# A change to a kernel

A Trainium2 kernel in Tile. Each change is traced through the code before it is run; then its result is given, and at the end why.

## The inputs

From the reference program:

~~~python
D_MODEL = 1024
BATCH = 1
SEQ = 512
DEPTH = 2
ATT_HEADS = 8
ATT_KV_HEADS = 2
HEAD_DIM = 64
IDX_HEADS = 8
IDX_DIM = 64
TOPK_MAX = 256
Q_BLOCK = 128
ROPE_THETA = 10000.0
RWKV_HEADS = 4
RWKV_HEAD = 64
RWKV_DECAY_LORA = 32
RWKV_A_LORA = 32
RWKV_MV_LORA = 32
RWKV_GATE_LORA = 64
RWKV_GN_EPS = 64e-5
GDN_HEADS = 4
GDN_HEAD = 64
GDN_CONV = 4
GDN_CHUNK = 64
D_FF = 2816
NORM_EPS = 1e-6
ATT_W = ATT_HEADS * HEAD_DIM
KV_W = ATT_KV_HEADS * HEAD_DIM
RWKV_W = RWKV_HEADS * RWKV_HEAD
GDN_W = GDN_HEADS * GDN_HEAD
MIX_W = ATT_W + RWKV_W + GDN_W
ATT_SPLITS = (ATT_W, KV_W, KV_W, IDX_HEADS * IDX_DIM, IDX_DIM, IDX_HEADS)
RWKV_SPLITS = (RWKV_W, RWKV_W, RWKV_W, RWKV_DECAY_LORA, RWKV_A_LORA, RWKV_GATE_LORA)
GDN_SPLITS = (GDN_W, GDN_W, GDN_W, GDN_W, GDN_HEADS, GDN_HEADS)
RWKV_IN = sum(RWKV_SPLITS)
GROUP_SPLITS = (sum(ATT_SPLITS), RWKV_IN, sum(GDN_SPLITS))
IN_W = sum(GROUP_SPLITS)
GRID_W = 64
CTX_LEN = 256
N_EVEN = (DEPTH + 1) // 2
N_ODD = DEPTH // 2
def setup_inputs(seed=0):
    out = dict(first_inputs(seed))
    for name, value in second_inputs(seed + 1).items():
        if name != "x":
            out[name + "_2"] = value
    return out
def setup_inputs(seed=0):
    import zlib
    import numpy as np
    out = dict(_drawn_inputs(seed))
    spreads = {}
    factors = {'att_q_norm': 8.0,
     'att_k_norm': 8.0,
     'rwkv_a0': 3.08,
     'rwkv_gn_w': 5.625,
     'rwkv_gn_b': 5.206,
     'rwkv_v0': 8.0,
     'rwkv_v_down': 7.233,
     'rwkv_v_up': 7.099,
     'gdn_o_norm': 4.679,
     'ctx_2': 6.401,
     'ada_b_2': 2.751,
     'norm1_g_2': 2.783,
     'norm2_g_2': 4.311,
     'q_norm_g_2': 8.0,
     'kv_norm_g_2': 8.0,
     'q_gain_2': 8.0,
     'k_gain_2': 8.0}
    for name, (base, spread) in spreads.items():
        noise = np.random.default_rng([zlib.crc32(name.encode()), seed]).standard_normal(out[name].shape)
        drawn = base * np.exp(spread * noise) if base else spread * noise
        out[name] = __import__('jax').numpy.asarray(drawn.astype(out[name].dtype))
    for name, factor in factors.items():
        out[name] = (out[name] * factor).astype(out[name].dtype)
    return out
~~~

## The kernel

This version passes the check below. Parts that the changes do not touch are left out, as marked.

~~~python
from contextlib import ExitStack, contextmanager
import math
import numpy as np
import concourse.bass as bass
import concourse.tile as tile
from concourse import mybir
from concourse._compat import with_exitstack
F32 = mybir.dt.float32
F32R = mybir.dt.float32r
I32 = mybir.dt.int32
BF16 = mybir.dt.bfloat16
AF = mybir.ActivationFunctionType
ALU = mybir.AluOpType
AX = mybir.AxisListType
D = 1024
T = 512
F = 2816
KD = D // 128
NF = F // 128
SL = 1024
EPS = 1e-6
DEC = math.exp(-0.5)
BIG = 1e30
SEL = -3e38
BUFS = {"xs": 16, "x": 8, "w": 4, "c": 17, "a": 17, "g": 12}
BANKS = {"pj": 2, "c": 2, "a": 2, "x": 2}
def _const_table():
    i = np.arange(128)
    same = (i[:, None] // 64) == (i[None, :] // 64)
# ... lines 30 to 40 left out
    a2 = np.concatenate([np.tile((p2 // 64).astype(f)[:, None] * inv2, 2), np.tile((p2 % 64).astype(f)[:, None] * inv2, 2)], 1).astype(f)
    sg2 = np.tile(np.repeat([-1.0, 1.0], 8), 2).astype(f)
# ... lines 43 to 52 left out
_CT = _const_table()
_CO = {}
# ... lines 55 to 58 left out
_CN = _o
_PF = [("ffn_norm0", 8), ("ffn_norm1", 8), ("mix_norm", 8), ("mu", 7), ("w0", 2), ("a0", 2), ("k_k", 2), ("k_a", 2),
       ("r_k", 2), ("gn_w", 2), ("gn_b", 2), ("v0", 2), ("conv", 24), ("o_norm", 1),
       ("q_norm", 64), ("k_norm", 64), ("a_log", 4), ("dt_bias", 4)]
_PO = {}
# ... lines 64 to 67 left out
_PN = _o
_QF = [("norm1_g0", 8), ("norm1_g1", 8), ("norm2_g0", 8), ("norm2_g1", 8), ("ada_b0", 48), ("ada_b1", 48), ("cc", 16),
       ("q_norm_g", 3), ("kv_norm_g", 2), ("conv_w", 12), ("q_gain", 96), ("k_gain", 96)]
_QO = {}
# ... lines 72 to 75 left out
_QN = _o
def bc(ap, shape):
    return ap.to_broadcast(shape)
class Net:
    def __init__(self, ctx, tc, cst):
        self.ctx, self.tc, self.nc = ctx, tc, tc.nc
        nc = self.nc
        self.xp = ctx.enter_context(tc.tile_pool(name="xp", bufs=1))
        self.sm = ctx.enter_context(tc.tile_pool(name="sm", bufs=2))
        self.fp = ctx.enter_context(tc.tile_pool(name="fp", bufs=1))
        self.wraw = ctx.enter_context(tc.tile_pool(name="wraw", bufs=3))
        self.whi = ctx.enter_context(tc.tile_pool(name="whi", bufs=2))
        self.wlo = ctx.enter_context(tc.tile_pool(name="wlo", bufs=2))
        self.ps = ctx.enter_context(tc.tile_pool(name="ps", bufs=1, space=bass.MemoryType.PSUM))
        self.dr = ctx.enter_context(tc.tile_pool(name="dr", bufs=1, space=bass.MemoryType.DRAM))
        self.cst = self.xp.tile([128, _CN], F32, name="cst")
        self.reset = self.xp.tile([128, T], BF16, name="reset")
        nc.gpsimd.memset(self.reset, 1.0)
        nc.gpsimd.memset(self.reset[:, 0:T:64], 0.0)
        self.uid = 0
        self.tags = ["cag"[i % 3] for i in range(33)] + ["c", "a"] * 5 + ["g"]
        self.tag = "w"
        self.base = 0
        self.next = {}
    def phase(self):
        self.base += 400000
        self.next = {}
        self.tc.cur_priority = self.base
    @contextmanager
    def stream(self, tag, level):
        old, pri = self.tag, self.tc.cur_priority
        key = (tag, level)
        self.tag, self.tc.cur_priority = tag, self.next.get(key, self.base + int(level * 40000))
        yield
        self.next[key] = self.tc.cur_priority
        self.tag, self.tc.cur_priority = old, pri
    def c(self, name):
        o, n = _CO[name]
        return self.cst[:, o:o + n]
    def f(self, name="f", dt=F32, tag=None):
        tag = tag or self.tag
        return self.fp.tile([128, T], dt, tag=tag, name=name, bufs=BUFS[tag])
    def bank(self, name="bank", tag=None):
        tag = tag or {"w": "pj", "g": "x"}.get(self.tag, self.tag)
        return self.ps.tile([128, 512], F32, tag=tag, name=name, bufs=BANKS[tag])
    def s(self, shape, name, bufs=2):
        return self.sm.tile(shape, F32, tag=f"{self.tag}_{name}", name=name, bufs=bufs)
    def slab(self, src, k, n):
        nc = self.nc
        raw = self.wraw.tile([128, SL], F32, tag="wraw", name="wraw")
        hi = self.whi.tile([128, SL], F32R, tag="whi", name="whi")
        lo = self.wlo.tile([128, SL], F32R, tag="wlo", name="wlo")
        nc.sync.dma_start(out=raw[:, :k * n].rearrange("p (k n) -> p k n", k=k), in_=src)
        nc.scalar.copy(out=hi[:, :k * n], in_=raw[:, :k * n])
        nc.vector.tensor_sub(out=lo[:, :k * n], in0=raw[:, :k * n], in1=hi[:, :k * n].bitcast(F32))
        v = lambda t: t[:, :k * n].rearrange("p (k n) -> p k n", k=k)
        return v(hi), v(lo)
    def mm3(self, out, wh, wl, xh, xl, start, stop):
        mm = self.nc.tensor.matmul
        mm(out, lhsT=wh, rhs=xh, start=start, stop=False)
        mm(out, lhsT=wh, rhs=xl, start=False, stop=False)
        mm(out, lhsT=wl, rhs=xh, start=False, stop=stop)
    def split(self, src, hi, lo):
        self.nc.scalar.copy(out=hi, in_=src)
        self.nc.vector.tensor_sub(out=lo, in0=src, in1=hi.bitcast(F32))
    def rsqrt(self, src, n, eps):
        nc = self.nc
        v, y, t = self.s([128, n], f"rsv{n}"), self.s([128, n], f"rsy{n}"), self.s([128, n], f"rst{n}")
        nc.vector.tensor_scalar(out=v, in0=src, scalar1=eps, scalar2=None, op0=ALU.add)
        nc.vector.tensor_scalar(out=y.bitcast(I32), in0=v.bitcast(I32), scalar1=-0.5, scalar2=float(0x5f3759df),
                                op0=ALU.mult, op1=ALU.add)
        for _ in range(3):
            nc.vector.tensor_mul(out=t, in0=y, in1=y)
            nc.vector.scalar_tensor_tensor(out=t, in0=t, scalar=-0.5, in1=v, op0=ALU.mult, op1=ALU.mult)
            nc.vector.scalar_tensor_tensor(out=y, in0=t, scalar=1.5, in1=y, op0=ALU.add, op1=ALU.mult)
        return y
    def split_x(self, x, g, level=0.002):
        nc = self.nc
        hi, lo = [], []
        for k in range(KD):
            hi.append(self.f(f"xh{k}", F32R, "xs"))
            lo.append(self.f(f"xl{k}", F32R, "xs"))
            nc.scalar.activation(out=hi[k], in_=x[k], func=AF.Copy, scale=g[:, k:k + 1])
            nc.vector.scalar_tensor_tensor(out=lo[k], in0=x[k], scalar=g[:, k:k + 1], in1=hi[k].bitcast(F32),
                                           op0=ALU.mult, op1=ALU.subtract)
        with self.stream("w", level):
            rc, r = self.rms(self.sumsq(x), "od", 4, EPS, "a")
        return (hi, lo, r), rc
    def rms(self, acc, ones, nt, eps, tag=None, copy=True):
# ... lines 165 to 169 left out
        rc = self.rsqrt(b[:, 0:2 * nt:2], nt, eps)
# ... lines 171 to 176 left out
        r = self.xp.tile([128, T], F32, tag="rstd", name="rstd", bufs=1)
        nc.vector.tensor_copy(out=r[:, :nt * 128], in_=b[:, :nt * 128])
        return rc, r
    def sumsq(self, xs, w=T):
        nc = self.nc
        acc = None
        for x in xs:
            sq = self.f("sq")
            nc.scalar.activation(out=sq[:, :w], in_=x, func=AF.Square)
            if acc is not None:
                nc.vector.tensor_add(out=sq[:, :w], in0=acc[:, :w], in1=sq[:, :w])
            acc = sq
        return acc
    def split_mod(self, x, G, sh, w=T, tag="xs"):
        nc = self.nc
        _, r = self.rms(self.sumsq(x, w), "od", w // 128, EPS, copy=False)
        per = T // w
        hi, lo = [], []
        for k in range(KD):
            if k % per == 0:
                th, tl = self.f("xh", F32R, tag), self.f("xl", F32R, tag)
            cs = slice((k % per) * w, (k % per + 1) * w)
            hi.append(th[:, cs])
            lo.append(tl[:, cs])
            h = self.f("hm")
            nc.vector.tensor_mul(out=h[:, :w], in0=x[k], in1=r[:, :w])
            for o in (hi[k], h[:, :w]):
                nc.scalar.activation(out=o, in_=h[:, :w], func=AF.Identity, scale=G[:, k:k + 1], bias=sh[:, k:k + 1])
            nc.vector.tensor_sub(out=lo[k], in0=h[:, :w], in1=hi[k].bitcast(F32))
        return hi, lo, None
    def ffn(self, x, xs, wg, wu, wd, scale):
        nc = self.nc
        xh, xl, r = xs
        hh, hl = [], []
        for f0 in range(0, NF, 2):
            tags = ("pj", "pj", "c", "c") if f0 % 4 == 0 else ("a", "a", "x", "x")
            pb = [[self.bank("pg", tags[2 * i + j]) for j in range(2)] for i in range(2)]
            for k0 in range(0, KD, 4):
                for j, w in enumerate((wg, wu)):
                    wh, wl = self.slab(w[k0 * 128:(k0 + 4) * 128, f0 * 128:(f0 + 2) * 128].rearrange("(k p) n -> p k n", p=128), 4, 256)
                    for i in range(2):
                        c = slice(i * 128, (i + 1) * 128)
                        for k in range(4):
                            self.mm3(pb[i][j], wh[:, k, c], wl[:, k, c], xh[k0 + k], xl[k0 + k], k0 + k == 0, k0 + k == KD - 1)
            for i in range(2):
                t1, t2 = self.f("t1"), self.f("t2")
                if r is not None:
                    nc.vector.tensor_mul(out=t1, in0=pb[i][0], in1=r)
                    nc.scalar.activation(out=t1, in_=t1, func=AF.Silu)
                    nc.vector.tensor_mul(out=t2, in0=pb[i][1], in1=r)
                    nc.vector.tensor_mul(out=t2, in0=t1, in1=t2)
                else:
                    nc.scalar.activation(out=t1, in_=pb[i][0], func=AF.Silu)
                    nc.vector.tensor_mul(out=t2, in0=pb[i][1], in1=t1)
                for l in (hh, hl):
                    l.append(self.f("h", F32R, self.tags[len(hh) + len(hl)]))
                self.split(t2, hh[-1], hl[-1])
        self.down(x, hh, hl, wd, list(range(NF)), scale)
    def down(self, x, hh, hl, w, order, scale, first="a"):
        nc = self.nc
        nk = len(order)
        for half in range(2):
            pb = [self.bank(f"pd{d}", t) for d, t in enumerate(("a", "a", "x", "x") if (half == 0) == (first == "a") else ("pj", "pj", "c", "c"))]
            for i0 in range(0, nk, 2):
                f0 = order[i0]
                wh, wl = self.slab(w[f0 * 128:(f0 + 2) * 128, half * 512:(half + 1) * 512]
                                   .rearrange("(k p) n -> p k n", p=128), 2, 512)
                for k, d in [(k, d) for k in range(2) for d in range(4)] if i0 < nk - 2 else [(k, d) for d in range(4) for k in range(2)]:
                    c = slice(d * 128, (d + 1) * 128)
                    self.mm3(pb[d], wh[:, k, c], wl[:, k, c], hh[f0 + k], hl[f0 + k], i0 + k == 0, i0 + k == nk - 1)
            for d in range(4):
                dd = half * 4 + d
                sc = scale if isinstance(scale, float) else scale[:, dd:dd + 1]
                nc.vector.scalar_tensor_tensor(out=x[dd], in0=pb[d], scalar=sc, in1=x[dd],
                                               op0=ALU.mult, op1=ALU.add)
class Mix:
    def __init__(self, net, l, x, par, w_in, lup, v_down, v_up, w_out, vfirst, fill):
        self.n, self.tc, self.nc = net, net.tc, net.nc
        self.l, self.x, self.par, self.w_in, self.vfirst = l, x, par, w_in, vfirst
        nc, n = self.nc, net
        self.sm = net.sm
        (self.xh, self.xl, self.r), self.rc = net.split_x(x, self.p("mix_norm"))
        xd = n.dr.tile([128, KD, T], F32, name=f"xd{l}")
        for k in range(KD):
            nc.sync.dma_start(out=xd[:, k], in_=x[k])
        self.lp = net.xp.tile([128, 256], F32, tag="lp", name="lp")
        nc.scalar.dma_start(out=self.lp, in_=lup)
        if l:
            self.v_down, self.v_up = v_down, v_up
        self.kr = []
        self.y, self.yh, self.yl = [None] * 8, [None] * 8, [None] * 8
        chain = lambda tag="c", level=0: n.stream(tag, level)
        def go(part, tag="c", level=0):
            with n.stream(tag, level):
                next(part, None)
        r0, r1, g0, g1, at = self.rwkv(0), self.rwkv(1), self.gdn(0), self.gdn(1), self.att_in()
        self.misc()
        with chain("x", 1):
            self.index_in()
        with chain():
            self.rwkv_in()
            self.kr.append(self.rwkv_kr(0))
        with chain("a"):
            self.kr.append(self.rwkv_kr(1))
        with chain("x", 1):
            for t in range(1, 4):
                self.index(t)
        go(r0)
        go(r1, "a")
        go(at, "g", 1)
        with chain():
            self.gdn_in()
        go(g0)
        go(r0)
        go(at, "g", 1)
        go(g1, "a")
        go(r1, "a")
        go(g0)
        go(g1, "a")
        go(fill, "w", 4)
        with chain("g", 1):
            self.att(0, "x", "x")
            self.att(1, "x", "x")
        go(g0)
        go(g1, "a")
        go(fill, "w", 4)
        with chain("g", 1):
            self.att(2, "x", "pj")
        go(fill, "w", 4)
        with chain("g", 1):
            self.att(3, "x", "pj")
            self.att_out()
        go(fill, "w", 4)
        with n.stream("c", 1):
            for i in (4, 5, 6, 7):
                self.yh[i], self.yl[i] = n.f("yh", F32R), n.f("yl", F32R)
                n.split(self.y[i], self.yh[i], self.yl[i])
        x[:] = [n.f("x", tag="x") for _ in range(KD)]
        with n.stream("w", 5):
            for k in range(KD):
                nc.sync.dma_start(out=x[k], in_=xd[:, k])
            net.down(x, self.yh, self.yl, w_out, [4, 5, 6, 7, 0, 1, 2, 3], 1.0, "p")
    def p(self, name, j=None):
        o, n = _PO[name]
        return self.par[:, o:o + n] if j is None else self.par[:, o + j:o + j + 1]
    def proj_fm(self, c0, n=128):
        with self.n.stream("w", 2):
            wh, wl = self.n.slab(self.w_in[:, c0:c0 + n].rearrange("(k p) n -> p k n", p=128), KD, n)
            b = self.n.bank("pf")
            for k in range(KD):
                self.n.mm3(b[:n], wh[:, k], wl[:, k], self.xh[k], self.xl[k], k == 0, k == KD - 1)
            P = self.n.f("pz")
            self.nc.vector.tensor_mul(out=P[:n], in0=b[:n], in1=self.r[:n])
        return P
    def proj_tm(self, c0, evac, tiles=range(4)):
        with self.n.stream("w", 2):
            bs = [self.n.bank("pt") for _ in range(2)]
            for kh in range(2):
                wh, wl = self.n.slab(self.w_in[kh * 512:(kh + 1) * 512, c0:c0 + 256].rearrange("(k p) n -> p k n", p=128), 4, 256)
                for j, t in enumerate(tiles):
                    o = bs[j // 2][:, (j % 2) * 256:(j % 2 + 1) * 256]
                    for k in range(4):
                        kk = kh * 4 + k
                        ts = slice(t * 128, (t + 1) * 128)
                        mm = self.nc.tensor.matmul
                        s0 = kh == 0 and k == 0 and j % 2 == 0
                        e0 = kh == 1 and k == 3 and (j % 2 == 1 or j == len(tiles) - 1)
                        mm(o, lhsT=self.xh[kk][:, ts], rhs=wh[:, k], start=s0, stop=False)
                        mm(o, lhsT=self.xh[kk][:, ts], rhs=wl[:, k], start=False, stop=False)
                        mm(o, lhsT=self.xl[kk][:, ts], rhs=wh[:, k], start=False, stop=e0)
            for j, t in enumerate(tiles):
                evac(t, bs[j // 2][:, (j % 2) * 256:(j % 2 + 1) * 256])
    def tr(self, out, in_):
        self.nc.tensor.transpose(out, in_, self.n.c("ident")[:in_.shape[0], :in_.shape[0]])
    def misc(self):
        nc, n = self.nc, self.n
        t = self.proj_fm(0, 80)
        b = n.bank("mxt")
        for i in range(4):
            self.tr(b[:, i * 80:(i + 1) * 80], t[:80, i * 128:(i + 1) * 128])
        self.xt = n.xp.tile([128, 4, 80], F32, tag="xt", name="xt")
        nc.scalar.copy(out=self.xt, in_=b[:, :320].rearrange("p (t c) -> p t c", t=4))
    def rope_tables(self, g):
        nc = self.nc
        cd = self.n.c("cosd").rearrange("p (t c) -> p t c", t=4)
        sd = self.n.c("sind").rearrange("p (t c) -> p t c", t=4)
        ab = self.n.f("ropet").rearrange("p (a t c) -> p a t c", a=2, t=4)
        a, b = ab[:, 0], ab[:, 1]
        g3 = g.rearrange("p (o c) -> p o c", o=1)
        nc.gpsimd.tensor_mul(out=a, in0=cd, in1=bc(g3, [128, 4, 64]))
        for h in range(2):
            o, s = slice(h * 32, h * 32 + 32), slice(32 - h * 32, 64 - h * 32)
            nc.gpsimd.tensor_mul(out=b[:, :, o], in0=sd[:, :, o], in1=bc(g3[:, :, s], [128, 4, 32]))
        return a, b
    def rope(self, x, a, b, nh, out):
        nc = self.nc
        x3 = x.rearrange("p (h c) -> p h c", h=nh)
        u3 = self.n.f("rpu", tag="x")[:, :nh * 64].rearrange("p (h c) -> p h c", h=nh)
        w = lambda m: bc(m.rearrange("p (o c) -> p o c", o=1), [128, nh, m.shape[1]])
        for h in range(2):
            o, s = slice(h * 32, h * 32 + 32), slice(32 - h * 32, 64 - h * 32)
            nc.vector.tensor_mul(out=u3[:, :, o], in0=x3[:, :, s], in1=w(b[:, o]))
        nc.gpsimd.tensor_mul(out=out, in0=x3, in1=w(a))
        nc.vector.tensor_add(out=out, in0=out, in1=u3)
# ... lines 381 to 393 left out
    def proj_q(self, c0, tiles=range(4)):
        qs = {t: self.n.f("qtm") for t in tiles}
        for s in range(2):
            self.proj_tm(c0 + s * 256, lambda t, b: self.nc.scalar.activation(
                out=qs[t][:, s * 256:(s + 1) * 256], in_=b, func=AF.Copy, scale=self.rc[:, t:t + 1]), tiles)
        return qs
    def index_in(self):
# ... lines 401 to 420 left out
        mk = n.xp.tile([128, 1152], BF16, tag="px", name="msk")
# ... lines 422 to 447 left out
        def evac(t, b):
            nc.scalar.activation(out=kk[:, t * 128:(t + 1) * 128], in_=b[:, 0:128], func=AF.Copy, scale=self.rc[:, t:t + 1])
            nc.scalar.activation(out=self.v[:, t], in_=b[:, 128:256], func=AF.Copy, scale=self.rc[:, t:t + 1])
# ... lines 451 to 481 left out
    def att_out(self):
        n = self.n
        for i in range(4):
            self.yh[i], self.yl[i] = n.f(f"yh{i}", F32R, "xs"), n.f(f"yl{i}", F32R, "xs")
            for t in range(4):
                ts = slice(t * 128, (t + 1) * 128)
                n.split(self.o[t][:, i * 128:(i + 1) * 128], self.yh[i][:, ts], self.yl[i][:, ts])
    def att(self, t, sb, pb):
        nc, n, sm = self.nc, self.n, self.sm
        self.rope(self.q[t], self.qab[0][:, t], self.qab[1][:, t], 8, self.q[t].rearrange("p (h c) -> p h c", h=8))
        qs = self.stack_q(self.q[t])
        w = (t + 1) * 128
        mx, nb, se, ri = [n.s([128, 8], f"sx{j}") for j in range(4)]
        o = n.bank("o", "x")
        qsc = self.qsc
        for g in range(2):
            p = [n.f("p", tag="x") for _ in range(4)]
            dg = [n.sm.tile([128, 128], F32, tag="dg", name="dg", bufs=4) for _ in range(4)]
            for r in range(4):
                h = g * 4 + r
                b = n.bank("s", sb)
                nc.tensor.matmul(b[:, :w], lhsT=qs[h], rhs=self.kh[g][:, :w], start=True, stop=False)
                nc.tensor.matmul(b[:, :w], lhsT=qs[h], rhs=self.kl[g][:, :w], start=False, stop=True)
                nc.vector.tensor_tensor_reduce(out=p[r][:, :w], in0=b[:, :w], in1=self.msk[t], scale=1.0, scalar=-3e38,
                                               op0=ALU.add, op1=ALU.max, accum_out=mx[:, h:h + 1])
                c = slice(t * 8 + h, t * 8 + h + 1)
                hs = slice(h, h + 1)
                nc.vector.scalar_tensor_tensor(out=nb[:, hs], in0=mx[:, hs], scalar=-1.0, in1=qsc[:, c], op0=ALU.mult, op1=ALU.mult)
                nc.scalar.activation(out=p[r][:, :w], in_=p[r][:, :w], func=AF.Exp, bias=nb[:, hs],
                                     scale=qsc[:, c], accum_out=se[:, hs])
                nc.vector.reciprocal(out=ri[:, hs], in_=se[:, hs])
                nc.scalar.activation(out=dg[r], in_=n.c("ident"), func=AF.Copy, scale=ri[:, hs])
            for s in range(t + 1):
                b = n.bank("pT", pb)
                for r in range(4):
                    nc.tensor.matmul(b[:, r * 128:(r + 1) * 128], lhsT=p[r][:, s * 128:(s + 1) * 128], rhs=dg[r],
                                     start=(r == 0), stop=(r == 3))
                pT = n.f("pT", tag="x")
                (nc.scalar.copy if s % 2 else nc.vector.tensor_copy)(out=pT, in_=b)
                for e in range(2):
                    nc.tensor.matmul(o[e * 64:(e + 1) * 64, g * 256:(g + 1) * 256],
                                     lhsT=self.v[:, s, g * 64:g * 64 + 64],
                                     rhs=pT.rearrange("p (a e q) -> p a e q", a=2, e=2)[:, :, e, :],
                                     start=(s == 0 and g == 0), stop=(s == t and g == 1))
        self.o.append(n.f("oe"))
        nc.scalar.copy(out=self.o[t], in_=o)
    def half(self, name):
        return [self.n.f(name).rearrange("p (i c) -> p i c", i=4) for _ in range(2)]
    def core(self, G, R, KH, RT, PC, extra=None, beta=None):
        nc, n, sm = self.nc, self.n, self.sm
        n.uid += 1
        s1 = n.dr.tile([64, 2064], F32, name=f"s1_{n.uid}")
        s2 = n.dr.tile([2, 64, 256], F32, name=f"s2_{n.uid}")
# ... lines 535 to 543 left out
        X = x16[:, 0].rearrange("p (r c) -> p r c", r=16)
# ... lines 545 to 556 left out
        xs = [xs2[:, a * 128:(a + 1) * 128].rearrange("p (i c) -> p i c", i=8) for a in range(2)]
        for a in range(2):
            q.dma_start(out=xs[a], in_=s2[a].rearrange("(i g) (r c) -> g r i c", i=8, r=16))
        def expand(xs, t):
            for th in range(2):
                nc.vector.tensor_mul(out=t[th].rearrange("p i (g c) -> p i g c", g=8),
                                     in0=bc(xs[:, th * 4:th * 4 + 4].rearrange("p i (o c) -> p i o c", o=1), [128, 4, 8, 16]),
                                     in1=bc(m16, [128, 4, 8, 16]))
# ... lines 565 to 567 left out
        for th in range(2):
            for e in range(2):
                L = G[th][e][:, :, 0:128]
                nc.vector.tensor_mul(out=L, in0=L, in1=w2(n.c("off16")))
        def prod(lhs, rhs, fin):
            for th in range(2):
                b = n.bank("lv")
                for i in range(4):
                    nc.tensor.matmul(b[:, i * 128:(i + 1) * 128], lhsT=lhs[th][:, i], rhs=rhs(th, i) if callable(rhs) else rhs[th][:, i],
                                     start=(i == 0), stop=(i == 3))
                fin(th, b.rearrange("p (i c) -> p i c", i=4))
        ST = self.half("ST")
        prod(X0, lambda th, i: G[th][i % 2][:, i // 2, 0:128], lambda h, b: nc.scalar.copy(out=ST[h], in_=b))
        v = R
        for _ in range(3):
# ... lines 583 to 587 left out
        WU = self.half("WU")
# ... lines 589 to 602 left out
        DG = n.f("DG").rearrange("p (c k) -> p c k", c=8)
        nc.gpsimd.tensor_mul(out=DG, in0=w2(n.c("i64"), 8), in1=bc(PC, [128, 8, 64]))
        M, B = self.half("M"), self.half("B")
# ... lines 606 to 632 left out
        S = self.half("S")
# ... lines 634 to 641 left out
    def compact(self, sq, sel):
        b = self.n.bank("cmp")
        for t in range(4):
            self.nc.tensor.matmul(b[:, 2 * t:2 * t + 2], lhsT=sq[:, t * 128:(t + 1) * 128], rhs=self.n.c(sel), start=(t == 0), stop=(t == 3))
        return b[:, 0:8]
    def spread(self, y):
        b = self.n.bank("spr")
        w = self.n.f("wide")
        self.nc.scalar.copy(out=w.rearrange("p (i c) -> p i c", i=8), in_=bc(y.rearrange("p (i o) -> p i o", o=1), [128, 8, 64]))
        for t in range(4):
            self.nc.tensor.matmul(b[:, t * 128:(t + 1) * 128], lhsT=w[:, t * 128:(t + 1) * 128],
                                  rhs=self.n.c("ident"), start=(t == 0), stop=(t == 3))
        return b
    def to_tm(self, x):
        b = self.n.bank("tm")
        for t in range(4):
            self.tr(b[:, t * 128:(t + 1) * 128], x[:, t * 128:(t + 1) * 128])
        return b.rearrange("p (i c) -> p i c", i=8)
    def shifted(self, c0, j, out):
        nc = self.nc
        P = self.proj_fm(c0)
        nc.scalar.activation(out=out, in_=P, func=AF.Copy, scale=self.omu[:, j:j + 1])
        nc.vector.scalar_tensor_tensor(out=out[:, 1:T], in0=P[:, 0:T - 1], scalar=self.p("mu", j), in1=out[:, 1:T],
                                       op0=ALU.mult, op1=ALU.add)
        return out
# ... lines 667 to 699 left out
    def rwkv_kr(self, hp):
        c0 = self.c0r
        k = self.shifted(c0 + 256 + hp * 128, 2 + hp, self.n.f("k"))
        return k, self.shifted(c0 + hp * 128, hp, self.n.f("r"))
    def rwkv(self, hp):
# ... lines 705 to 736 left out
        AR = [n.f("AR").rearrange("p (u a c) -> p u a c", u=2, a=2) for _ in range(2)]
# ... lines 738 to 741 left out
        be, ka = n.f("be"), n.f("ka")
# ... lines 743 to 751 left out
        R = self.half("R")
# ... lines 753 to 758 left out
        BH, KH, V = [n.f(nm).rearrange("p (i c) -> p i c", i=8) for nm in ("BH", "KH", "V")]
        nc.scalar.copy(out=BH, in_=self.to_tm(bh))
        nc.scalar.copy(out=KH, in_=self.to_tm(kh))
        nc.scalar.copy(out=V, in_=self.to_tm(v))
        mask = n.cst[:, _CO["strict"][0]:_CO["strict"][0] + 256]
        m2 = bc(mask.rearrange("p (o c) -> p o c", o=1), [128, 2, 256])
        GB = [[n.f("GB").rearrange("p (u c) -> p u c", u=2) for e in range(2)] for th in range(2)]
        def within(src, dst, th):
            for e in range(2):
                es = slice(e * 64, e * 64 + 64)
                b = n.bank("G")
                for u in range(2):
                    t = th * 2 + u
                    nc.tensor.matmul(b[:, u * 256:(u + 1) * 256], lhsT=src[es, t * 128:(t + 1) * 128],
                                     rhs=AR[th][es, u].rearrange("p a c -> p (a c)"), start=(u == 0), stop=(u == 1))
                nc.vector.tensor_mul(out=dst[e], in0=b.rearrange("p (u c) -> p u c", u=2), in1=m2)
        for th in range(2):
            within(be, GB[th], th)
        YE = n.f("YE")
        for th in range(2):
            GK = [n.f("GK").rearrange("p (u c) -> p u c", u=2) for e in range(2)]
# ... lines 780 to 790 left out
        RT = n.f("RT")
# ... lines 792 to 798 left out
        nc.scalar.copy(out=y, in_=b)
# ... lines 800 to 809 left out
    def conv(self, c0, j, name):
        nc = self.nc
        P = self.proj_fm(c0)
        o, t = self.n.f(name), self.n.f("cv")
        nc.scalar.activation(out=t, in_=P, func=AF.Copy, scale=self.p("conv", 18 + j))
        for i in range(3):
            d = 3 - i
            nc.vector.scalar_tensor_tensor(out=t[:, d:T], in0=P[:, 0:T - d], scalar=self.p("conv", i * 6 + j), in1=t[:, d:T],
                                           op0=ALU.mult, op1=ALU.add)
        nc.scalar.activation(out=o, in_=t, func=AF.Sigmoid)
        nc.vector.tensor_mul(out=o, in0=o, in1=t)
        return o
# ... lines 822 to 846 left out
    def gdn(self, hp):
        nc, n, sm, c0, g, eg = self.nc, self.n, self.sm, self.c0g, self.gg, self.eg
        hs = slice(2 * hp, 2 * hp + 2)
# ... lines 850 to 870 left out
        KQ = [n.f("KQ").rearrange("p (u a c) -> p u a c", u=2, a=2) for _ in range(2)]
# ... lines 872 to 878 left out
        R = self.half("R")
        KH = n.f("KH").rearrange("p (i c) -> p i c", i=8)
# ... lines 881 to 889 left out
        DD, GA = [[[n.f(nm).rearrange("p (u c) -> p u c", u=2) for e in range(2)] for th in range(2)] for nm in ("DD", "GA")]
# ... lines 891 to 913 left out
        nc.scalar.copy(out=w.rearrange("p (t e c) -> p t e c", t=4, e=2),
                              in_=bc(g[:, :, hs].rearrange("p t (e o) -> p t e o", o=1), [128, 4, 2, 64]))
        b = n.bank("gl")
        for t in range(4):
            nc.tensor.matmul(b[:, 2 * t:2 * t + 2], lhsT=w[:, t * 128:(t + 1) * 128], rhs=n.c("sel"), start=(t == 0), stop=(t == 3))
        pc = n.s([128, 8, 1], "pcg")
        nc.scalar.activation(out=pc, in_=b[:, 0:8].rearrange("p (c o) -> p c o", o=1), func=AF.Exp)
        bY = yield from self.core(GA, R, KH, qg, pc, beta=self.beta[:, :, hs].rearrange("p t (e o) -> p t e o", o=1))
        y = n.f("y")
        nc.scalar.copy(out=y, in_=bY)
# ... lines 924 to 926 left out
        nc.vector.scalar_tensor_tensor(out=y, in0=y, scalar=self.p("o_norm", 0), in1=self.spread(rs), op0=ALU.mult, op1=ALU.mult)
        self.y[6 + hp] = n.f("yo", tag="xs")
        nc.vector.tensor_mul(out=self.y[6 + hp], in0=y, in1=z)
class Block2:
    def __init__(self, net, par):
        self.n, self.tc, self.nc, self.par = net, net.tc, net.nc, par
        self.sm = net.sm
        self.tr = lambda out, in_: self.nc.tensor.transpose(out, in_, net.c("ident")[:in_.shape[0], :in_.shape[0]])
    def p(self, name):
        o, n = _QO[name]
        return self.par[:, o:o + n]
    def ada(self, w, l):
        nc, n = self.nc, self.n
        if l == 0:
            self.act = n.xp.tile([128, 8, 32], F32, name="act")
            nc.gpsimd.memset(self.act, 0.0)
            nc.scalar.activation(out=self.act[:, :, 0:2], in_=self.p("cc").rearrange("p (k c) -> p k c", c=2), func=AF.Silu)
            self.mod, self.G = [], []
        m = n.xp.tile([128, 2, 48], F32, name=f"mod{l}")
        o = self.p(f"ada_b{l}")
        ts = []
        for q in range(3):
            b = n.bank("ada")
            for k in range(KD):
                raw = [n.wraw.tile([128, SL], F32, tag="wraw", name="wraw") for _ in range(2)]
                for i in range(2):
                    nc.sync.dma_start(out=raw[i], in_=w[l, k * 128:(k + 1) * 128, q * 2048 + i * 1024:q * 2048 + (i + 1) * 1024])
                for g in (0, 2, 1, 3):
                    nc.tensor.matmul(b[g * 32:(g + 1) * 32], lhsT=self.act[:, k], rhs=raw[g // 2][:, (g % 2) * 512:(g % 2 + 1) * 512],
                                     start=(k == 0), stop=(k == KD - 1))
            ts.append(n.f("adt"))
            nc.scalar.copy(out=ts[q], in_=b)
            yield
        for q, t in enumerate(ts):
            b = n.bank("adT")
            for i in range(4):
                self.tr(b[:, i * 128:(i + 1) * 128], t[:, i * 128:(i + 1) * 128])
            for c in range(2):
                j = slice(q * 16, (q + 1) * 16)
                v = lambda a: a.rearrange("p (g i) -> p g i", g=4)
                nc.vector.tensor_add(out=v(m[:, c, j]), in0=b.rearrange("p (i g r) -> p g i r", i=4, g=4)[:, :, :, c], in1=v(o[:, j]))
        self.mod.append(m)
        G = n.xp.tile([128, 3, 8], F32, name=f"G{l}")
        for i, (c, j, nm) in enumerate(((0, 1, "norm1_g"), (0, 4, "norm2_g"), (1, 1, "norm1_g"))):
            nc.vector.scalar_tensor_tensor(out=G[:, i], in0=m[:, c, j * 8:(j + 1) * 8], scalar=1.0, in1=self.p(f"{nm}{l}"),
                                           op0=ALU.add, op1=ALU.mult)
        self.G.append(G)
    def mv(self, l, j, c=0):
        return self.mod[l][:, c, j * 8:(j + 1) * 8]
    def proj(self, w, c0, m, hi, lo, width=T):
        n = self.n
        wh, wl = n.slab(w[:, c0:c0 + m].rearrange("(k p) n -> p k n", p=128), KD, m)
        b = n.bank("pf", "pj")
        for k in range(KD):
            n.mm3(b[:m, :width], wh[:, k], wl[:, k], hi[k], lo[k], k == 0, k == KD - 1)
        return b
    def gained(self, xs, g, w):
        nc, n = self.nc, self.n
        hs, ls = [], []
        for j, x in enumerate(xs):
            if j % (T // w) == 0:
                h, l = n.f("gh", F32R), n.f("gl", F32R)
            c = slice((j % (T // w)) * w, (j % (T // w) + 1) * w)
            hs.append(h[:, c])
            ls.append(l[:, c])
            nc.scalar.activation(out=hs[j], in_=x, func=AF.Copy, scale=g[:, j:j + 1])
            nc.vector.scalar_tensor_tensor(out=ls[j], in0=x, scalar=g[:, j:j + 1], in1=hs[j].bitcast(F32), op0=ALU.mult, op1=ALU.subtract)
        return hs, ls
    def latent_kv(self, w_in, hi, lo, w, pe):
        nc, n = self.nc, self.n
        per = T // w
        ckv = [n.f("ckv")] if per == 2 else [n.f("ckv") for _ in range(2)]
        ckv = [ckv[j // per][:, (j % per) * w:(j % per + 1) * w] for j in range(2)]
        for j in range(2):
            nc.scalar.copy(out=ckv[j], in_=self.proj(w_in, 384 + j * 128, 128, hi, lo, w)[:, :w])
        b = self.proj(w_in, 640, 32, hi, lo, w)
        t = n.f("pef")
        nc.scalar.copy(out=t[:32, :w], in_=b[:32, :w])
        b = n.bank("peT")
        for i in range(w // 128):
            self.tr(b[:, i * 32:(i + 1) * 32], t[:32, i * 128:(i + 1) * 128])
        nc.scalar.copy(out=pe, in_=b[:, 0:w // 4].rearrange("p (t c) -> p t c", c=32))
        rc, _ = n.rms(n.sumsq(ckv, w), "okv", w // 128, EPS)
        return self.gained(ckv, self.p("kv_norm_g"), w), rc
    def conv(self, w_in, hh, hl, j):
        nc, n = self.nc, self.n
        gate, P, t = n.f("gate"), n.f("cz"), n.f("cv", tag="g")
        nc.scalar.copy(out=gate, in_=self.proj(w_in, 672 + j * 128, 128, hh, hl))
        nc.scalar.copy(out=P, in_=self.proj(w_in, 672 + 512 + j * 128, 128, hh, hl))
        nc.vector.tensor_mul(out=P, in0=self.proj(w_in, 672 + 1024 + j * 128, 128, hh, hl), in1=P)
        cw = self.p("conv_w")
        nc.scalar.activation(out=t, in_=P, func=AF.Copy, scale=cw[:, 4 + j:5 + j])
        for i, to, fr in ((0, slice(1, T), slice(0, T - 1)), (2, slice(0, T - 1), slice(1, T))):
            nc.vector.scalar_tensor_tensor(out=t[:, to], in0=P[:, fr], scalar=cw[:, i * 4 + j:i * 4 + j + 1], in1=t[:, to],
                                           op0=ALU.mult, op1=ALU.add)
        nc.vector.tensor_mul(out=t, in0=t, in1=gate)
        return t
    def rope32(self, x, t):
        nc, n = self.nc, self.n
        nt, nh = x.shape[1], x.shape[2]
        cos2 = n.c("cos2").rearrange("p (t o c) -> p t o c", t=4, o=1)[:, t:t + nt]
        sin2 = n.c("sin2").rearrange("p (t o c) -> p t o c", t=4, o=1)[:, t:t + nt]
        u = n.f("ru", tag="w")[:, :nt * nh * 32].rearrange("p (t h c) -> p t h c", t=nt, h=nh)
        for a in range(4):
            o, s = slice(a * 8, a * 8 + 8), slice((a ^ 1) * 8, (a ^ 1) * 8 + 8)
            nc.vector.tensor_mul(out=u[:, :, :, o], in0=x[:, :, :, s], in1=bc(sin2[:, :, :, o], [128, nt, nh, 8]))
        nc.vector.tensor_mul(out=x, in0=x, in1=bc(cos2, [128, nt, nh, 32]))
        nc.vector.tensor_add(out=x, in0=x, in1=u)
    def mla(self, x, ctx, w_in, w_uq, w_ukv, w_o):
        nc, n, sm = self.nc, self.n, self.sm
        G, mv = self.G[0], self.mv
        xd = n.dr.tile([128, KD, T], F32, name="xd2")
        px = n.xp.tile([128, 12, 32], F32, tag="px", name="px")
        pe, per = px[:, 0:6], px[:, 6:12]
        lat, krc = [None] * 2, [None] * 2
        with n.stream("c", 0):
            ct = [n.f("ctx") for _ in range(4)]
            for k in range(4):
                nc.sync.dma_start(out=ct[k].rearrange("p (k c) -> p k c", k=2), in_=ctx[:, 2 * k:2 * k + 2])
            ch, cl, _ = n.split_mod([ct[k // 2][:, (k % 2) * 256:(k % 2 + 1) * 256] for k in range(KD)], G[:, 2], mv(0, 0, 1), 256, "c")
            lat[1], krc[1] = self.latent_kv(w_in, ch, cl, 256, pe[:, 4:6])
        hh, hl, _ = n.split_mod(x, G[:, 0], mv(0, 0))
        for k in range(KD):
            nc.sync.dma_start(out=xd[:, k], in_=x[k])
        conv = lambda j: self.conv(w_in, hh, hl, j)
        ys = []
        with n.stream("a", 0):
            cq = [n.f("cq") for _ in range(3)]
            for j in range(3):
                nc.scalar.copy(out=cq[j], in_=self.proj(w_in, j * 128, 128, hh, hl))
            qrc, _ = n.rms(n.sumsq(cq), "oq", 4, EPS)
            qh, ql = self.gained(cq, self.p("q_norm_g"), T)
            lat[0], krc[0] = self.latent_kv(w_in, hh, hl, T, pe[:, 0:4])
        with n.stream("w", 3):
            ys.append(conv(0))
        with n.stream("c", 0):
            qg, kg = self.p("q_gain"), self.p("k_gain")
            gg = sm.tile([128, 64], F32, name="gg2", bufs=1)
            nc.vector.tensor_mul(out=gg, in0=qg[:, 0:64], in1=kg[:, 0:64])
            w2 = lambda m: bc(m.rearrange("p (o c) -> p o c", o=1), [128, 4, m.shape[1]])
            q = [[n.f("q96")[:, 0:384].rearrange("p (t h c) -> p t h c", t=2, h=2) for _ in range(2)] for _ in range(4)]
            qss = n.s([128, 32], "qss2", 1)
            for hp in range(4):
                wh, wl = n.slab(w_uq[:, hp * 192:(hp + 1) * 192].rearrange("(k p) n -> p k n", p=128), 3, 192)
                for th in range(2):
                    b = n.bank("q96")
                    for tt in range(2):
                        ts = slice((2 * th + tt) * 128, (2 * th + tt + 1) * 128)
                        o = b[:, tt * 192:(tt + 1) * 192]
                        for k in range(3):
                            nc.tensor.matmul(o, lhsT=qh[k][:, ts], rhs=wh[:, k], start=(tt + k == 0), stop=False)
                            nc.tensor.matmul(o, lhsT=qh[k][:, ts], rhs=wl[:, k], start=False, stop=False)
                            nc.tensor.matmul(o, lhsT=ql[k][:, ts], rhs=wh[:, k], start=False, stop=(tt + k == 3))
                    Q = q[hp][th]
                    for tt in range(2):
# ... lines 1082 to 1160 left out
        def attend(hp, Qs, Ks, t):
# ... lines 1162 to 1165 left out
            for e in range(2):
# ... lines 1167 to 1187 left out
                for s, w in enumerate((T, 256)):
                    dg = n.sm.tile([128, 128], F32, tag="dg", name="dg", bufs=4)
# ... lines 1190 to 1219 left out
    def fourier(self, x, cd, ct, w_f):
        nc, n = self.nc, self.n
        hh, hl, _ = n.split_mod(x, self.G[1][:, 0], self.mv(1, 0))
        dh, dl = n.slab(cd.rearrange("(k p) n -> p k n", p=128), 2, 512)
        A = []
# ... lines 1225 to 1237 left out
        for half in range(2):
# ... lines 1239 to 1252 left out
            for i in range(4):
                d = half * 4 + i
                Fh[d], Fl[d] = n.f("Fh", F32R, "xs"), n.f("Fl", F32R, "xs")
                n.split(banks[i], Fh[d], Fl[d])
        n.down(x, Fh, Fl, w_f, list(range(KD)), self.mv(1, 2), "p")
    def ffn(self, x, l, w1, w3, w2):
        n = self.n
        n.ffn(x, n.split_mod(x, self.G[l][:, 1], self.mv(l, 3)), w1, w3, w2, self.mv(l, 5))
@with_exitstack
def kernel_body(ctx: ExitStack, tc: tile.TileContext, a: dict, out: bass.AP):
    nc = tc.nc
    n = Net(ctx, tc, a["cst"])
    par2 = n.xp.tile([128, _QN], F32, name="par2")
    x = [n.f("x", tag="x") for _ in range(KD)]
    pars = [n.sm.tile([128, _PN], F32, name=f"par{l}", bufs=1) for l in range(2)]
    nc.sync.dma_start(out=x[0], in_=a["xT"][:, 0])
    nc.sync.dma_start(out=pars[0], in_=a["par"][0])
    n.phase()
    for k in range(1, 4):
        nc.sync.dma_start(out=x[k], in_=a["xT"][:, k])
    with n.stream("w", 0.0015):
        for k in range(4, KD):
            nc.sync.dma_start(out=x[k], in_=a["xT"][:, k])
    with n.stream("w", 0.003):
        for t, s in ((n.cst, a["cst"]), (pars[1], a["par"][1]), (par2, a["par2"])):
            nc.sync.dma_start(out=t, in_=s)
    vf = [n.dr.tile([128, T], F32, name=f"vf{hp}") for hp in range(2)]
    b2 = Block2(n, par2)
    for l in range(2):
        par = pars[l]
        P = lambda nm: par[:, _PO[nm][0]:_PO[nm][0] + 8]
        if l:
            n.phase()
        n.ffn(x, n.split_x(x, P("ffn_norm0"), 0.002 if l else .006)[0], a["ffn_w_gate"][l, 0], a["ffn_w_up"][l, 0], a["ffn_w_down"][l, 0], 0.5)
        n.phase()
        Mix(n, l, x, par, a["w_in"][l], a["lup"][l], a["v_down"], a["v_up"], a["w_out"][l], vf, b2.ada(a["ada_w"], l))
        n.phase()
        n.ffn(x, n.split_x(x, P("ffn_norm1"))[0], a["ffn_w_gate"][l, 1], a["ffn_w_up"][l, 1], a["ffn_w_down"][l, 1], 0.5)
    n.phase()
    b2.mla(x, a["ctxT"], a["w_in_2"], a["w_uq"], a["w_ukv"], a["w_o"])
    n.phase()
    b2.ffn(x, 0, a["ffn_w1"][0], a["ffn_w3"][0], a["ffn_w2"][0])
    n.phase()
    b2.fourier(x, a["cd"], a["ct"], a["w_fourier"])
    n.phase()
    b2.ffn(x, 1, a["ffn_w1"][1], a["ffn_w3"][1], a["ffn_w2"][1])
    for k in range(KD):
        nc.sync.dma_start(out=out[:, k], in_=x[k])
def _layout(i):
    fm = lambda v: np.ascontiguousarray(np.asarray(v).reshape(-1, 128).T)
    row = lambda v: np.broadcast_to(np.asarray(v).reshape(1, -1), (128, np.asarray(v).size))
    xT = lambda v: np.ascontiguousarray(np.asarray(v)[0].T.reshape(KD, 128, -1).transpose(1, 0, 2))
    par = []
    for l in range(2):
        d = {"ffn_norm0": fm(i["ffn_norm"][l, 0]), "ffn_norm1": fm(i["ffn_norm"][l, 1]), "mix_norm": fm(i["mix_norm"][l]),
             "mu": fm(i["rwkv_mu"][l]), "v0": fm(i["rwkv_v0"][0]), "conv": fm(i["gdn_conv"][l]),
             "o_norm": np.tile(np.asarray(i["gdn_o_norm"][l]), 2)[:, None], "q_norm": row(i["att_q_norm"][l]),
             "k_norm": row(i["att_k_norm"][l]), "a_log": row(i["gdn_a_log"][l]), "dt_bias": row(i["gdn_dt_bias"][l])}
        for nm in ("w0", "a0", "k_k", "k_a", "r_k", "gn_w", "gn_b"):
            d[nm] = fm(i[f"rwkv_{nm}"][l])
        par.append(np.concatenate([d[k] for k, _ in _PF], 1))
    A, R = 1352, 1352 + 896
    idx = np.concatenate([np.arange(1280, 1352), np.arange(R + 1024, R + 1032), np.arange(768, 1280), np.arange(512, 768),
                          np.arange(0, 512), np.arange(A, R), np.arange(R, R + 1024)])
    lup = np.concatenate([np.asarray(i[f"rwkv_{nm}"]) for nm in ("w_up", "a_up", "g_up")], 1)
    d = {"q_norm_g": fm(i["q_norm_g_2"][0]), "kv_norm_g": fm(i["kv_norm_g_2"][0]), "conv_w": fm(i["conv_w_2"][0]),
         "q_gain": row(i["q_gain_2"][0]), "k_gain": row(i["k_gain_2"][0]),
# ... lines 1320 to 1337 left out
def kernel(**inputs):
    import concourse.bacc as _bacc
    from concourse.bass_utils import run_bass_kernel_spmd as _run
    nc = _bacc.Bacc("TRN2", target_bir_lowering=False, num_devices=1)
    arrays = _layout(inputs)
    aps = {k: nc.dram_tensor(f"in_{k}_dram", v.shape, mybir.dt.from_np(v.dtype), kind="ExternalInput").ap() for k, v in arrays.items()}
    out = nc.dram_tensor("out_0_dram", (128, KD, T), F32, kind="ExternalOutput").ap()
    with tile.TileContext(nc) as tc:
        kernel_body(tc, aps, out)
    r = _run(nc, [{f"in_{k}_dram": v for k, v in arrays.items()}], core_ids=[0])
    y = np.asarray(r.results[0]["out_0_dram"])
    return np.ascontiguousarray(y.transpose(2, 1, 0).reshape(1, T, D))
~~~

## The check

Each version is built for the chip and then run in the instruction-level simulator with its race detector on. The run must end, and the outputs must be finite and agree with the reference within bounds. A version can fail by a data race, a semaphore race, a deadlock, NaN or inf, wrong values, a read of memory that it has not written, or a refusal by the build. The simulator fills memory that was never written with NaN and refuses most reads of bytes that still belong to an earlier tile. Tile gives a tile its slot at its first write; tiles of one tag take their slots in the order in which the code first writes them, while other ready work may be reordered; a deadlock over slots is found when the kernel is built.

## Change 1, to the kernel above

~~~diff
--- before.py
+++ after.py
@@ -250,7 +250,7 @@
                 nc.vector.scalar_tensor_tensor(out=x[dd], in0=pb[d], scalar=sc, in1=x[dd],
                                                op0=ALU.mult, op1=ALU.add)
 class Mix:
-    def __init__(self, net, l, x, par, w_in, lup, v_down, v_up, w_out, vfirst, fill):
+    def __init__(self, net, l, x, par, w_in, lup, v_down, v_up, w_out, vfirst, fill, ctx):
         self.n, self.tc, self.nc = net, net.tc, net.nc
         self.l, self.x, self.par, self.w_in, self.vfirst = l, x, par, w_in, vfirst
         nc, n = self.nc, net
@@ -297,6 +297,7 @@
         with chain("g", 1):
             self.att(0, "x", "x")
             self.att(1, "x", "x")
+        go(ctx, "w", 4)
         go(g0)
         go(g1, "a")
         go(fill, "w", 4)
@@ -306,6 +307,7 @@
         with chain("g", 1):
             self.att(3, "x", "pj")
             self.att_out()
+        go(ctx, "w", 4)
         go(fill, "w", 4)
         with n.stream("c", 1):
             for i in (4, 5, 6, 7):
@@ -1032,19 +1034,28 @@
             nc.vector.tensor_mul(out=u[:, :, :, o], in0=x[:, :, :, s], in1=bc(sin2[:, :, :, o], [128, nt, nh, 8]))
         nc.vector.tensor_mul(out=x, in0=x, in1=bc(cos2, [128, nt, nh, 32]))
         nc.vector.tensor_add(out=x, in0=x, in1=u)
-    def mla(self, x, ctx, w_in, w_uq, w_ukv, w_o):
+    def context(self, ctx, w_in):
+        nc, n = self.nc, self.n
+        self.cpe, self.crc = n.xp.tile([128, 2, 32], F32, name="cpe"), n.xp.tile([128, 2], F32, name="crc")
+        self.clat = n.dr.tile([2, 128, T], F32, name="clat")
+        ct = [n.f("ctx", tag="xs") for _ in range(4)]
+        for k in range(4):
+            nc.sync.dma_start(out=ct[k].rearrange("p (k c) -> p k c", k=2), in_=ctx[:, 2 * k:2 * k + 2])
+        ch, cl, _ = n.split_mod([ct[k // 2][:, (k % 2) * 256:(k % 2 + 1) * 256] for k in range(KD)], self.G[0][:, 2], self.mv(0, 0, 1), 256)
+        yield
+        (hs, ls), rc = self.latent_kv(w_in, ch, cl, 256, self.cpe)
+        nc.vector.tensor_copy(out=self.crc, in_=rc)
+        for i, t in enumerate((hs, ls)):
+            nc.sync.dma_start(out=self.clat[i, :, 0:256], in_=t[0].bitcast(F32))
+            nc.sync.dma_start(out=self.clat[i, :, 256:512], in_=t[1].bitcast(F32))
+    def mla(self, x, w_in, w_uq, w_ukv, w_o):
         nc, n, sm = self.nc, self.n, self.sm
         G, mv = self.G[0], self.mv
         xd = n.dr.tile([128, KD, T], F32, name="xd2")
         px = n.xp.tile([128, 12, 32], F32, tag="px", name="px")
         pe, per = px[:, 0:6], px[:, 6:12]
-        lat, krc = [None] * 2, [None] * 2
-        with n.stream("c", 0):
-            ct = [n.f("ctx") for _ in range(4)]
-            for k in range(4):
-                nc.sync.dma_start(out=ct[k].rearrange("p (k c) -> p k c", k=2), in_=ctx[:, 2 * k:2 * k + 2])
-            ch, cl, _ = n.split_mod([ct[k // 2][:, (k % 2) * 256:(k % 2 + 1) * 256] for k in range(KD)], G[:, 2], mv(0, 0, 1), 256, "c")
-            lat[1], krc[1] = self.latent_kv(w_in, ch, cl, 256, pe[:, 4:6])
+        lat, krc = [None] * 2, [None, self.crc]
+        nc.gpsimd.tensor_copy(out=pe[:, 4:6], in_=self.cpe)
         hh, hl, _ = n.split_mod(x, G[:, 0], mv(0, 0))
         for k in range(KD):
             nc.sync.dma_start(out=xd[:, k], in_=x[k])
@@ -1059,6 +1070,12 @@
             lat[0], krc[0] = self.latent_kv(w_in, hh, hl, T, pe[:, 0:4])
         with n.stream("w", 3):
             ys.append(conv(0))
+        with n.stream("c", 0):
+            lat[1] = []
+            for i in range(2):
+                t = n.f("clat", F32R)
+                nc.sync.dma_start(out=t.bitcast(F32), in_=self.clat[i])
+                lat[1].append([t[:, j * 256:(j + 1) * 256] for j in range(2)])
         with n.stream("c", 0):
             qg, kg = self.p("q_gain"), self.p("k_gain")
             gg = sm.tile([128, 64], F32, name="gg2", bufs=1)
@@ -1285,11 +1302,11 @@
             n.phase()
         n.ffn(x, n.split_x(x, P("ffn_norm0"), 0.002 if l else .006)[0], a["ffn_w_gate"][l, 0], a["ffn_w_up"][l, 0], a["ffn_w_down"][l, 0], 0.5)
         n.phase()
-        Mix(n, l, x, par, a["w_in"][l], a["lup"][l], a["v_down"], a["v_up"], a["w_out"][l], vf, b2.ada(a["ada_w"], l))
+        Mix(n, l, x, par, a["w_in"][l], a["lup"][l], a["v_down"], a["v_up"], a["w_out"][l], vf, b2.ada(a["ada_w"], l), b2.context(a["ctxT"], a["w_in_2"]) if l else iter(()))
         n.phase()
         n.ffn(x, n.split_x(x, P("ffn_norm1"))[0], a["ffn_w_gate"][l, 1], a["ffn_w_up"][l, 1], a["ffn_w_down"][l, 1], 0.5)
     n.phase()
-    b2.mla(x, a["ctxT"], a["w_in_2"], a["w_uq"], a["w_ukv"], a["w_o"])
+    b2.mla(x, a["w_in_2"], a["w_uq"], a["w_ukv"], a["w_o"])
     n.phase()
     b2.ffn(x, 0, a["ffn_w1"][0], a["ffn_w3"][0], a["ffn_w2"][0])
     n.phase()
~~~

### Trace

1. The hunks, in order.
- `Mix.__init__` gains the generator `ctx`.
- First `go(ctx, "w", 4)`, after `att(1)`: runs `context` to its `yield`; tags "xs", "w", PSUM.
- Second `go(ctx, "w", 4)`, after `att_out()`: runs `latent_kv`; tags "w", "wraw", "whi", "wlo", banks "pj".
- New `context`: `cpe` [128,2,32], `crc` [128,2], DRAM `clat` [2,128,512]; four `ct` tiles in "xs"; `split_mod(..., 256)` with default tag "xs"; four DMAs to `clat`.
- `mla` loses the "c" context block; `krc[1]` is `crc`; GpSimd copies `cpe` into `pe[:, 4:6]`.
- `mla` reloads `clat` into two F32R "c" tiles through `t.bitcast(F32)`.
- `kernel_body` passes `context` for l=1 and an empty iterator for l=0.

2. Are `self.G[0]` and `self.mv(0, 0, 1)` set when `context` starts? `ada` yields three times, and `go(fill, ...)` is called four times per `Mix`. The fourth call in layer 0 reaches `self.mod.append(m)` and `self.G.append(G)`. The generator body first runs in layer 1, so both lists hold entry 0. For l=0, `next(part, None)` on the empty iterator does nothing.

3. How many "xs" slots does part one need? `BUFS["xs"]` is 16.
- `split_x` writes 16 tiles `xh`, `xl`. Outside `split_x` they are read by `proj_fm` and `proj_tm` only.
- `context` writes 4 `ct`. With w=256, `per` = 2, so k = 0, 2, 4, 6 each open a `th`, `tl` pair: 8 tiles. That makes 12.
- These 12 wait for `xh`/`xl` to be released. Are readers of them traced after the first `go(ctx)`? Of the parts still to run, `go(g0)`, `go(g1)` in their third step, `att(2)` and `att(3)` need a look; the others (`go(fill)`, `att_out`, the second `go(ctx)`, the closing splits and `down`) do not read them. The printed `att` calls no projection. The third `gdn` step resumes inside `core` and ends with `n.f("yo", tag="xs")`. The yields of `gdn`, `core` and `att_in` are left out, so a late projection is not shown; the printed ending multiplies by `z`, already an SBUF tile.
- `ct[k]` has its last reader in `tensor_mul(out=h, in0=x[k], ...)`, inside part one. All 12 fit at once in 16, and the 4 `ct` then free.

4. Does "w" (4 slots) suffice in part one? `sumsq` chains `sq` tiles, two live at a time. `hm` is one per k, released after `tensor_sub(out=lo[k], ...)`. `rms(..., copy=False)` is partly left out; its default bank under stream "w" is "pj", 2 slots, and `r` is held across the eight k. The later "pj" users in `Mix` are `ada`, `att(2, "x", "pj")`, `att(3, "x", "pj")`, part two and `down`, traced after part one, and part one needs nothing from them. No cycle shows here.

5. What holds "xs" between the two `go(ctx)` calls? Written in code order:
- 8 tiles `ch`/`cl`, live until `latent_kv` in part two.
- 2 tiles `yo` from `self.y[6 + hp] = n.f("yo", tag="xs")`, assuming the third `go` ends each `gdn`. They must exist by the `n.stream("c", 1)` block, and no `go(g0)` or `go(g1)` follows, so they are written before `att_out`.
- Possibly 2 more for `self.y[4]`, `self.y[5]`; the end of `rwkv` is left out and they are not counted.
- `att_out`: `n.f(f"yh{i}", F32R, "xs"), n.f(f"yl{i}", F32R, "xs")` for i = 0..3: 8 tiles, read by `net.down` at the end.

The sum is 8 + 2 + 8 = 18 against 16. Before the change it was 2 + 8 = 10, or 12. After `yo`, 6 slots are free: i = 0, 1, 2 take them. At i = 3, `yh3` and `yl3` find none and wait for a release.

6. Which release can come? Three candidates.
- `yh0..2`, `yl0..2` are released by `down`, whose order ends `0, 1, 2, 3` and needs `yh[3]`. With order [4..7, 0..3], i0 = 4 reads `hh[0]`, `hh[1]`, and `half` = 1, in other banks, reads them again at its own i0 = 4. This release is not counted on here.
- `yo` is released by `n.split(self.y[i], self.yh[i], self.yl[i])` in stream "c". Its outputs are tag "c" tiles, 17 slots, and its input is ready once `gdn` ends. It is traced after `att_out` but reads nothing from it, and Tile may reorder ready work of another tag. This frees both `yo` slots if 8 "c" slots can be had; after `g0` finishes, its "c" tiles are released.
- `ch`/`cl` are released by the three `proj` calls of `latent_kv`. These use "wraw", "whi", "wlo", "pj" and "w". The earlier first writes in those tags, among them `ada` q = 0, 1, 2 (`wraw`, bank "ada" in "pj", `adt` in "w") and the `pT` banks of `att(2)`, `att(3)`, are traced before `att_out`. None depends on `att_out`.

So the "xs" excess alone resolves, provided part two can obtain its "w" tiles.

7. Can it? Count "w" at the second `go(ctx)`. Three `go(fill, "w", 4)` calls precede it in layer 1: after the gdn step before `att(0)`, before `att(2)`, before `att(3)`. Each executes `ts.append(n.f("adt"))` and `nc.scalar.copy(out=ts[q], in_=b)` under tag "w". The three `adt` tiles are read only by `self.tr(...)` in the fourth call. They hold 3 of 4 slots. This also corrects step 4: at the first `go(ctx)` one `adt` is live, leaving 3, still enough for two `sq` or one `hm`.

8. Run `latent_kv` with one free slot. `per == 2`, so `ckv = [n.f("ckv")]`, tag "w": the fourth slot is taken at `nc.scalar.copy(out=ckv[0], ...)`. Next `t = n.f("pef")` needs a fifth. `ckv` is released only after `sumsq(ckv, w)` and `gained`, whose `sq`, `gh`, `gl` are also "w" tiles, first written after `pef`. So `pef` waits for an `adt` release.

9. Can the `adt` readers run early? The fourth `ada` part does `b = n.bank("adT")`, tag "pj" under stream "w", first written by transposes of `ts[0]`. Tiles of one tag are first written in code order. The "pj" tiles before it are three "pf", then `b = n.bank("peT")`, then the banks of `rms`. "peT" is first written by `self.tr(b[:, i * 32:...], t[:32, ...])`, which reads `pef`. The cycle: `pef` waits for an `adt` slot; `adt` release waits for "adT"; "adT" follows "peT" in "pj"; "peT" waits for `pef`. No other "w" holder exists to break it, since `ckv` depends on tiles behind `pef`. The old code ran `latent_kv` in "c" with 17 slots.

10. Remaining places. `latent_kv` writes all of `cpe` from `b[:, 0:64]`, and `crc` [128,2] matches nt = 2. `clat[i]` columns 0:256 and 256:512 are both written before the reload. The GpSimd copy is SBUF to SBUF, legal. The DMAs use F32 on both sides, so no cast is asked of the sync queue; whether a DMA-written F32R tile is accepted as a matmul operand the Trainium skill does not say. SBUF growth is small.

11. Weighing. The slot cycle of steps 7 to 9 follows from printed lines and holds on every schedule, and slot deadlocks are found at build. The "xs" overflow of step 5 has escape routes and ranks below it. A possible refusal over the F32R reload lies later in the program and is uncertain. The forecast is a deadlock reported when the kernel is built.

Verdict before the run: it deadlocks (chance of passing: 4 in 100).

### Result

The version deadlocked.

~~~text
DeadlockException: Deadlock detected!
Tile pef_16346 (needed by I-16347, InstTensorCopy from kernel.py::1006) is waiting for a slot of tag 'w' of pool 'fp' (bufs=4); all of that tag's slots are held by adt_15242, adt_15809, adt_16033, ckv_16250.
Tile whi_16512 (needed by I-16515, InstTensorCopy from kernel.py::129) is waiting for a slot of tag 'whi' (without tag= or offset=, a tile's tag is its name) of pool 'whi' (bufs=2); all of that tag's slots are held by whi_16452, whi_16482.
Tile wraw_16609 (needed by I-16612, InstDMACopy from kernel.py::128) is waiting for a slot of tag 'wraw' (without tag= or offset=, a tile's tag is its name) of pool 'wraw' (bufs=3); all of that tag's slots are held by wraw_16511, wraw_16541, wraw_16579.
If the tiles on a line above must be live at the same time, raise bufs= for their tag or give some of them another tag.
  line 1362, in kernel: with tile.TileContext(nc) as tc:
~~~

## Trying a fix

Steps 7 to 9 found it: `pef_16346` needs a fifth "w" slot beside `adt_15242`, `adt_15809`, `adt_16033` and `ckv_16250`. A repair must give part two's scratch tiles and its "peT" bank another tag; stream "c" has 17 slots and previously ran `latent_kv`.

~~~diff
--- before.py
+++ after.py
@@ -308,5 +308,5 @@
             self.att(3, "x", "pj")
             self.att_out()
-        go(ctx, "w", 4)
+        go(ctx, "c", 4)
         go(fill, "w", 4)
         with n.stream("c", 1):
~~~

`ckv`, `pef`, `sq`, `gh` and `gl` now draw from "c", and "peT" no longer stands before "adT" in "pj", so the last `ada` part can free the three `adt` tiles. Tag "c" must serve part two before its eight `yh`/`yl` tiles; the finished `gdn` should leave room. Remaining risks are the 18 "xs" tiles of step 5, a few more small tiles in SBUF, and a refusal of the F32R tile loaded by DMA. Chance of passing: 66 in 100.

The patched version passed the check.

The run confirms that "c" holds part two before the eight `yh`/`yl` tiles, that the 18 "xs" tiles of step 5 do not block, and that the F32R reload is accepted; the patched version was not run on a chip. The patch cures the fault and keeps the change whole. It gives up some freedom in "c", where those `yh`/`yl` tiles are now first written after part two's tiles. The forecast that the finished `gdn` leaves room in "c" rested partly on left-out lines. The word "must" in the try is too strong: placing the last `go(fill, "w", 4)` before the second `go(ctx, "w", 4)` would also break this cycle, since "adT" would then come before "peT" in "pj".

## Why change 1 failed

The rule that decides the case is given with the check: a tile gets its slot at its first write, and tiles of one tag are first written in code order. It binds slots of "w" and banks of "pj" alike. Before the change the three `adt` tiles were held just as long, but the context's `latent_kv` ran inside `mla`, in stream "c" with 17 slots, after `ada` had ended.

On a chip. The build stops while the instructions are being ordered, so no program exists and nothing reaches a chip.

The trace in hindsight. The forecast was right by the real cause, and the deciding steps 7, 8 and 9 hold. Steps 3 to 6 rested partly on left-out lines of `gdn`, `core`, `rms` and `rwkv`. The "xs" excess of step 5 is absent from the message; the patched version leaves both places of `go(ctx, ...)` as they were, and it still builds, which agrees with the escape routes of step 6. It also keeps the F32R reload doubted in step 10, which the build and simulator accept.

To carry over. When a block moves into another stream, count its own live tiles and those of the same tag that interleaved generators hold across a `yield`, against the tag's `bufs`. Then check whether their readers write into a tag whose code order places them behind the moved block.
